# A change to a kernel

A Trainium2 kernel in raw Bass. Each change is traced through the code before it is run; then its result is given, and at the end why.

## The inputs

From the reference program:

~~~python
D_MODEL = 1024
BATCH = 1
SEQ = 128
DEPTH = 2
DEC_BATCH = 1
DEC_SEQ = 512
PAST_LEN = 256
GRID_W = 64
N_EVEN = (DEPTH + 1) // 2
N_ODD = DEPTH // 2
MIX_W = D_MODEL
HALF_W = MIX_W // 2
H_A = 4
DV_A = HALF_W // H_A
DK_A = DV_A // 2
GATE_RANK = 16
GLA_TAU = 16.0
GLA_CHUNK = 64
HD_B = 128
H_B = HALF_W // HD_B
KV_B = H_B // 2
HY_W = HALF_W
FILT_EMB = 33
FILT_BANDS = (FILT_EMB - 1) // 2
FILT_HID = 64
HY_MIN_DECAY = math.log(1e-2) / 1.5
HY_MAX_DECAY = math.log(1e-2) / 0.3
H_D = 4
V_D = HALF_W // H_D
NOPE_D = V_D
ROPE_D = NOPE_D // 2
Q_RANK = D_MODEL // 4
KV_RANK = D_MODEL // 8
FFN_H = -(-8 * D_MODEL // (3 * 256)) * 256
ROPE_THETA = 10000.0
Q_BLOCK = 128
EPS = 1e-6
EVEN_SIZES = [H_A * DK_A, H_A * DK_A, H_A * DV_A, H_A * DV_A, GATE_RANK, GATE_RANK, H_B * HD_B, KV_B * HD_B, KV_B * HD_B]
EVEN_SPLITS = [int(s) for s in np.cumsum(EVEN_SIZES)[:-1]]
IN_EVEN = sum(EVEN_SIZES)
ODD_SIZES = [3 * HY_W, Q_RANK, KV_RANK, ROPE_D]
IN_ODD = sum(ODD_SIZES)
~~~

The reference program's inputs, by name, type and shape:

~~~text
x_prompt: float32 [1, 128, 1024]
x_sample: float32 [1, 512, 1024]
state_gla_fwd: float32 [1, 1, 4, 64, 128]
state_gla_bwd: float32 [1, 1, 4, 64, 128]
cache_gqa_k: float32 [1, 1, 256, 2, 128]
cache_gqa_v: float32 [1, 1, 256, 2, 128]
cache_mla_ckv: float32 [1, 1, 256, 128]
cache_mla_kpe: float32 [1, 1, 256, 64]
c: float32 [1, 1024]
c_ctx: float32 [1024]
w_mod: float32 [2, 1024, 6144]
b_mod: float32 [2, 6144]
w_in_even: float32 [1, 1024, 2592]
w_gla_gate_f: float32 [1, 16, 256]
b_gla_gate_f: float32 [1, 256]
w_gla_gate_b: float32 [1, 16, 256]
b_gla_gate_b: float32 [1, 256]
g_gla_norm: float32 [1, 128]
g_gqa_q: float32 [1, 128]
g_gqa_k: float32 [1, 128]
w_out_even: float32 [1, 1024, 1024]
w_in_odd: float32 [1, 1024, 1984]
w_hy_conv: float32 [1, 3, 1536]
b_hy_conv: float32 [1, 1536]
hy_skip: float32 [1, 512]
w_filt1: float32 [1, 33, 64]
b_filt1: float32 [1, 64]
filt_freq: float32 [1, 64]
w_filt2: float32 [1, 64, 64]
b_filt2: float32 [1, 64]
w_filt3: float32 [1, 64, 1024]
g_mla_q: float32 [1, 256]
w_mla_qb: float32 [1, 256, 768]
g_mla_kv: float32 [1, 128]
w_mla_kvb: float32 [1, 128, 1024]
w_out_odd: float32 [1, 1024, 1024]
w_ffn_in: float32 [2, 1024, 5632]
w_ffn_out: float32 [2, 2816, 1024]
g_final: float32 [1024]
~~~

## The kernel

This version passes the check below. Parts that the changes do not touch are left out, as marked.

~~~python
from contextlib import ExitStack
import math
import numpy as np
import concourse.bass as bass
from concourse import mybir
F32 = mybir.dt.float32
F32R = mybir.dt.float32r
I8 = mybir.dt.int8
ACT = mybir.ActivationFunctionType
ALU = mybir.AluOpType
AX = mybir.AxisListType
P = 128
D = 1024
KD = D // P
LS, LP = 512, 128
T = LS + LP
TT = T // P
T1 = 384
T2 = T - T1
TS = T + 2
PAST = 256
NKEY = PAST + T
H_A, DK, DV = 4, 64, 128
HP = H_A // 2
H_B, KV_B, HD = 4, 2, 128
H_D, NOPE, ROPE, V_D = 4, 128, 64, 128
# ... lines 27 to 29 left out
HY = 512
# ... lines 31 to 93 left out
VEC = {}
# ... lines 95 to 99 left out
    VEC[_name] = _row
    _row += _n
NVEC = _row
U_EVEN = 0
N_EVEN_U = 11
def build_program(nc, i_, o_):
    ctx = ExitStack()
    with ctx:
        def sem(name):
            return ctx.enter_context(nc.semaphore(name))
        sb_at = {}
        place = [(nc.sbuf_base + 31) // 32 * 32]
        def sb(name, shape, dt=F32, at=None):
            size = int(np.prod(shape[1:])) * (1 if dt == I8 else 4)
            if at is None:
                at = place[0]
                place[0] = (at + size + 31) // 32 * 32
                assert place[0] <= nc.sbuf_usable_end, (name, place[0])
            sb_at[name] = at
            return nc.alloc_sbuf_tensor_at(name, shape, dt, offset=at)
        x = sb("x", [P, KD, T])
        hh_at = place[0]
        hin_a = [sb(f"in_a_{n}", [P, KD, TS], F32R) for n in ("high", "rest")]
        hlo_at = sb_at["in_a_rest"]
        ident = sb("ident", [P, P])
        ones = sb("ones", [P, P])
        vecs = sb("vecs", [P, NVEC])
# ... lines 127 to 135 left out
        ssq = sb("ssq", [P, T])
        sq = sb("sq", [P, 2, T])
        tmp = sb("tmp", [P, 2, T])
        hbuf = sb("hbuf", [P, 4, T], at=sb_at["sq"])
        perm = sb("perm", [P, 2, P])
        work_at = place[0]
# ... lines 142 to 145 left out
        phase_at = place[0]
        phase_end = nc.sbuf_usable_end
        def area(start, end):
            pos = [start]
            def take(name, shape, dt=F32):
                at = pos[0]
                t = sb(name, shape, dt, at=at)
                pos[0] = (at + int(np.prod(shape[1:])) * (1 if dt == I8 else 4) + 31) // 32 * 32
                assert pos[0] <= end, (name, pos[0] - end)
                return t
            return take
        ta = area(phase_at, phase_end)
        hin_b = [ta(f"in_b_{n}", [P, KD, TS], F32R) for n in ("high", "rest")]
        b_end = sb_at["in_b_rest"] + KD * TS * 4
        tokens = lambda pair: [t[:, :, 2:TS] for t in pair]
        hhi, hlo = tokens(hin_a)
        hhi_b, hlo_b = tokens(hin_b)
        gact = ta("gact", [P, 2, T])
        hidf = ta("hidf", [P, 2, T])
        ta = area(phase_at, phase_end)
# ... lines 166 to 168 left out
        ta = area(phase_at + 12 * 4 * HY, phase_end)
# ... lines 170 to 172 left out
        ta = area(sb_at["whi0"] + 4096, sb_at["modw0"] - TT * HY * 4)
# ... lines 174 to 188 left out
        ta = area(phase_at, phase_end)
# ... lines 190 to 199 left out
        ta = area(work_at, phase_at)
# ... lines 201 to 222 left out
        prob_at = 32768 + work_at
        ta = area(prob_at, phase_at)
# ... lines 225 to 235 left out
        gp = sb("gp", [P, 2, HY], at=phase_end // 32 * 32 - 4096)
        UW = 644
        CW = UW - 3
        ta = area(hh_at, sb_at["ident"])
        uh = ta("uh", [P, 12, UW])
        cq = ta("cq", [P, 2, T])
        kp = ta("kp", [P, T])
        ta = area(b_end, phase_end // 32 * 32 - 8192)
        ckv = ta("ckv", [P, NKEY])
        kpz = ta("kpz", [P, 2, NKEY])
        cachec = ta("cachec", [P, PAST // P, P])
        cachep = ta("cachep", [P, PAST // P, 2, ROPE])
        ckout = ta("ckout", [P, P + ROPE])
        x1c = sb("x1c", [P, 4, UW], at=sb_at["ssq"])
        gv, x0c = uh[:, 4:8], uh[:, 8:12]
        ta = area(work_at, sb_at["modw0"])
        gvt = ta("gvt", [P, TT, HY])
# ... lines 253 to 282 stand in the diff
        s_const = sem("constants_loaded")
        s_zero = sem("rows_zeroed")
        s_ones = sem("ones_set")
        vec_t = sem("vectors_transposed")
# ... lines 287 to 299 left out
        w_hi = sem("weights_high_ready")
        w_lo = sem("weights_rest_ready")
        unit_done = sem("unit_multiplied")
        unit_free = [sem(f"unit_evacuated{s}") for s in range(2)]
# ... lines 304 to 381 left out
        w_kpe = sem("rotary_key_weights_doubled")
        u_shift = sem("projections_shifted")
        pads = sem("pads_zeroed")
        c_mid = sem("conv_middle")
        c_ok = sem("conv_done")
        gv_ok = sem("gated_values")
        gv_t = sem("gated_values_transposed")
        gv_c = sem("gated_values_copied")
        h_ld = sem("hyena_loaded")
# ... lines 391 to 396 stand in the diff
        y_f = sem("hyena_out")
        y_hi = sem("hyena_high")
        y_lo = sem("hyena_rest")
        l_ld = sem("mla_cache_loaded")
        l_w = sem("mla_weights_loaded")
        l_t = sem("mla_cache_transposed")
        l_c = sem("mla_cache_copied")
        l_sq = sem("mla_squared")
        l_ss = sem("mla_summed")
        l_rs = sem("mla_rstd")
        l_n = sem("mla_normed")
        l_ot = sem("mla_out_transposed")
        l_oc = sem("mla_out_copied")
        l_sw = sem("mla_halves_swapped")
        l_rk = sem("mla_key_rotated")
        l_mm = sem("mla_projected")
        l_ev = sem("mla_copied")
        l_rq = sem("mla_queries_rotated")
# ... lines 415 to 423 left out
        N_FFN_U = sum(GROUPS) + KD * len(GROUPS)
        U_ODD = U_FFN0 + N_FFN_U
        U_OUT1 = U_ODD + 8
# ... lines 427 to 443 left out
        bctx = ExitStack()
        block = bctx.enter_context(nc.Block())
        def wcols(w, c0, n, kt=KD):
# ... lines 447 to 453 stand in the diff
            return qg[:, 2 * k:2 * k + 2] if k < 2 else kg[:, :, PAST:NKEY]
        @block.sync
        def _(sp):
            sp.dma_start(ident[:, :], i_["c_ident"]).then_inc(s_vec, 16)
            for t in range(TT):
                src = i_["x_sample"][0, t * P:(t + 1) * P] if t < LS // P else i_["x_prompt"][0]
                sp.dma_start(xin[:, t], src).then_inc(s_x[t], 16)
            sp.wait_ge(s_x[2], 16)
            for m in range(MOD_FIRST):
                src = i_["w_mod"][0, :, m * 256:(m + 1) * 256].rearrange("(k p) n -> p k n", p=P)
                sp.dma_start(mod_first[m][:, :].rearrange("p (k n) -> p k n", k=KD), src).then_inc(m_first[m], 16)
            sp.dma_start(dft[:, :, :], i_["c_dft"].rearrange("(t p) f -> p t f", p=P)).then_inc(s_const, 16)
            sp.dma_start(dftp[:, :], i_["c_dft_p"]).then_inc(s_const, 16)
            sp.dma_start(perm[:, :, :], i_["c_perm"]).then_inc(s_const, 16)
# ... lines 468 to 470 left out
            def mod_load(layer, m, s, wait=True):
                if wait:
                    sp.wait_ge(m_mm, 24 * layer + m - 1)
                src = i_["w_mod"][layer, :, bass.ds(m * 256, 256)].rearrange("(k p) n -> p k n", p=P)
                sp.dma_start(modw[s][:, :].rearrange("p (k n) -> p k n", k=KD), src).then_inc(m_w[s], 16)
            def w_load(u, s, src, kt, n, wait=True):
                if wait:
                    sp.wait_ge(w_lo, u - 1)
                sp.dma_start(raw[s][:, 0:kt * n].rearrange("p (k n) -> p k n", k=kt), src).then_inc(w_raw[s], 16)
# ... lines 480 to 526 left out
            def out_loads(u0, w, kt, with_mod=False):
                def body(i, last):
                    for j in range(2):
                        src = w[:, bass.ds(i * 256 + j * P, P)].rearrange("(k p) n -> p k n", p=P)
# ... lines 531 to 535 left out
            def ffn_loads(layer, u0, with_mod):
                t0 = 0
# ... lines 538 to 557 left out
            sp.dma_start(gcos[:, :, :], spilled[:, 0:4]).then_inc(g_in, 16)
            sp.dma_start(gsin[:, :, :], spilled[:, 4:8]).then_inc(g_in, 16)
            sp.dma_start(gp[:, :, :], spilled[:, 8:10]).then_inc(g_in, 16)
# ... lines 561 to 591 stand in the diff
            sp.wait_ge(at_lo, 40)
            out_loads(U_OUT1, i_["w_out_odd"][0], KD)
            ffn_loads(1, U_FFN1, False)
# ... lines 595 to 600 left out
        def _(pool):
# ... lines 602 to 604 left out
            pool.memset(ones[:, :], 1.0).then_inc(s_ones, 1)
# ... lines 606 to 611 left out
            def after(ins):
                n_step[0] += 1
                ins.then_inc(pool_step, 1)
                pool.wait_ge(pool_step, n_step[0])
            def level_diff(r):
# ... lines 617 to 620 left out
                for side, dst in enumerate((lvl_q[r % 3], lvl_k[r % 3])):
                    if side and h == 1:
                        continue
                    if side and r == 1:
                        pool.wait_ge(unit_done, N_EVEN_U)
# ... lines 626 to 674 left out
        def _(pe):
# ... lines 676 to 723 left out
            def norm_sum(q):
                pe.wait_ge(ssq_added, KD * (q + 1))
                pe.matmul(pm[:, 0:T1], ones[:, :], ssq[:, 0:T1], start=True, stop=True)
                pe.matmul(pt[:, 0:T2], ones[:, :], ssq[:, T1:T], start=True, stop=True).then_inc(ssq_sum, 1)
# ... lines 728 to 1057 left out
            def ffn_units(layer, q, u0, with_mod, h_in, hidden):
                def middle():
# ... lines 1060 to 1063 left out
                t0 = 0
                for gn in GROUPS:
                    def body(i, last):
                        for j in range(2):
                            first = t0 == 0 and isinstance(i, int) and i == 0 and j == 0
                            ring_unit(u0 + 2 * i + j, (u0 + j) // 2 + i, (u0 + j) % 2, KD, 256, *h_in,
                                      (h_lo, KD * q) if first else None, halves=True, lead=2,
                                      middle=middle if first else None)
# ... lines 1072 to 1077 left out
                    pairs(pe, gn, body, peel_first=t0 == 0)
                    if with_mod and t0 + gn == NF:
                        mod_tr(2 * NMOD - 1)
                    u0 += gn
                    final = layer == 1 and t0 + gn == NF
                    (last_out_units if final else out_units)(u0, gn, *hidden, (hid_lo, NF * layer + t0))
                    u0 += KD
                    t0 += gn
# ... lines 1086 to 1185 stand in the diff
        def _(act):
            n_step = [0]
            def after(ins):
                n_step[0] += 1
                ins.then_inc(act_step, 1)
                act.wait_ge(act_step, n_step[0])
            def inv_sqrt(dst, parts):
                for cols, src in parts:
                    ins = act.activation(dst[:, cols], src, ACT.Ln, bias=epst[:, :])
                after(ins)
                return act.activation(dst, dst, ACT.Exp, scale=-0.5)
            def vec(name, src, rows):
                r = VEC[name]
                act.dma_start(vrow[r:r + rows, 0:src.shape[-1]], src).then_inc(s_vec, 16)
# ... lines 1200 to 1215 left out
            act.dma_start(delta[:, :], i_["c_delta"].to_broadcast([P, HY])).then_inc(f_ld, 16)
# ... lines 1217 to 1489 left out
            def ffn_stage(layer, q, u0, nxt, hidden, h_out):
                t0 = 0
                for gn in GROUPS:
                    def body(i, last):
                        for j in range(2):
# ... lines 1495 to 1498 left out
                            act.wait_ge(g_pre, NF * layer + t0 + 2 * i + j + 1)
# ... lines 1500 to 1503 left out
                            act.wait_ge(hid_f, NF * layer + t0 + 2 * i + j + 1)
                            act.activation(hidden[:, bass.ds(2 * i + j, 1), :].rearrange("p a t -> p (a t)"), hidf[:, j],
                                           ACT.Copy).then_inc(hid_hi, 1)
# ... lines 1507 to 1520 left out
            def middle_taps(g, units):
                act.wait_ge(u_shift, units)
                if g:
                    act.wait_ge(c_ok, 4 * g)
                for n in range(4 * g, 4 * g + 4):
                    m = (n + 4) % 12
                    w = vecs[:, VEC["w_hy_conv"] + 12 + m:VEC["w_hy_conv"] + 13 + m]
# ... lines 1528 to 1595 stand in the diff
            out_stage(U_OUT1, 1024, (2048, NF // 2 + 1), 3, hin_a[0])
            ffn_stage(1, 3, U_FFN1, None, hhi_b, None)
        @block.vector
        def _(dve):
            n_step = [0]
            def after(ins):
                n_step[0] += 1
                ins.then_inc(dve_step, 1)
                dve.wait_ge(dve_step, n_step[0])
            dve.wait_ge(vec_t, 1)
            dve.tensor_copy(vecs[:, :], pt[:, 0:NVEC]).then_inc(vec_c, 1)
            dve.tensor_copy(bmod[:, :], pt[:, P:P + 96]).then_inc(vec_c, 1)
            def add_square(q, n):
                dve.wait_ge(sq_ready, KD * q + n + 1)
                if n == 0:
                    dve.tensor_copy(ssq[:, :], sq[:, 0]).then_inc(ssq_added, 1)
                else:
                    dve.wait_ge(ssq_added, KD * q + n)
                    dve.tensor_tensor(ssq[:, :], ssq[:, :], sq[:, n % 2], ALU.add).then_inc(ssq_added, 1)
# ... lines 1615 to 1991 left out
            def outer_taps(g):
                for n in range(4 * g, 4 * g + 4):
                    m = (n + 4) % 12
                    dst = (x1c, gv, x0c)[g][:, m % 4, 0:CW]
                    w = lambda tap: vecs[:, VEC["w_hy_conv"] + 12 * tap + m:VEC["w_hy_conv"] + 12 * tap + m + 1]
                    dve.wait_ge(c_mid, n + 1)
                    after(dve.scalar_tensor_tensor(dst, uh[:, m, 0:CW], w(0), dst, ALU.mult, ALU.add))
                    dve.scalar_tensor_tensor(dst, uh[:, m, 2:2 + CW], w(2), dst, ALU.mult, ALU.add).then_inc(c_ok, 1)
                    if g == 1:
                        dve.wait_ge(c_ok, n + 1)
                        dve.tensor_tensor(dst, dst, x1c[:, m % 4, 0:CW], ALU.mult).then_inc(gv_ok, 1)
            def odd_scaled(n):
                u = U_ODD + n
                s = u % 2
                p = sets[s]
                dve.wait_ge(unit_done, u + 1)
                if n == 0:
                    dve.wait_ge(rs_ready, 3)
                if n >= 2:
                    dve.wait_ge(u_shift, n - 1)
# ... lines 2012 to 2023 stand in the diff
                    for j, t in enumerate((ckv[:, PAST:NKEY], kp[:, :])):
                        dve.tensor_tensor(t[:, 0:T1], p[:, j, 2:2 + T1], rstd[:, 0, 0:T1], ALU.mult)
                        ins = dve.tensor_tensor(t[:, T1:T], t2[:, j], rstd[:, 0, T1:T], ALU.mult)
                ins.then_inc(unit_free[s], 1)
            for n in range(8):
# ... lines 2029 to 2047 stand in the diff
                dve.tensor_tensor(t4[0], a, gc[m], ALU.mult)
                dve.tensor_tensor(t4[1], b, gs[m], ALU.mult)
                dve.tensor_tensor(t4[2], a, gs[m], ALU.mult)
                after(dve.tensor_tensor(t4[3], b, gc[m], ALU.mult))
                dve.tensor_tensor(a, t4[0], t4[1], ALU.subtract)
                after(dve.tensor_tensor(b, t4[2], t4[3], ALU.add))
            def fold(i):
                r, r_, m, m_ = (spec[:, 4 * i + n] for n in range(4))
# ... lines 2056 to 2058 left out
                dve.tensor_tensor(m, m, m_, ALU.add).then_inc(y_ok, 1)
# ... lines 2060 to 2062 left out
            unfold(1)
            product(0, 1)
            fold(0)
            dve.wait_ge(y_ok, 1)
# ... lines 2067 to 2109 stand in the diff
                dve.tensor_tensor(kpz[rows, a, PAST:PAST + LS], rot2[rows, 0, :], rot2[rows, 1, :], ALU.add)
                ins = dve.tensor_copy(kpz[rows, a, PAST + LS:NKEY], kp[rows, LS:T])
            ins.then_inc(l_rk, 1)
            dve.wait_ge(l_rk, 1)
# ... lines 2114 to 2122 stand in the diff
            out_stage(1, 0, U_OUT1, 1024, 2048, 3, (hin_a, 1, 1))
            ffn_stage(1, 3, U_FFN1, None, False, (hhi_b, hlo_b), None)
            dve.wait_ge(fin_s, 1)
            after(dve.tensor_copy(rcol[:, 0:TT], ua[:, 1, 0:TT]))
            dve.wait_ge(fin_s, 2)
            dve.tensor_tensor(rcol[:, 0:TT], rcol[:, 0:TT], ub[:, 1, 0:TT], ALU.add).then_inc(fin_m, 1)
# ... lines 2129 to 2131 left out
            dve.tensor_copy(yout[:, 4, col], pt[:, 0:P]).then_inc(fin_c, 1)
# ... lines 2133 to 2145 left out
    arrays, ins, outs = {}, {}, []
    for name, a in [(n, np.ascontiguousarray(inputs[n])) for n in _INS] + list(host_constants().items()):
        arrays[f"in_{name}"] = a
        ins[name] = nc.dram_tensor(f"in_{name}", a.shape, mybir.dt.from_np(a.dtype), kind="ExternalInput").ap()
# ... lines 2150 to 2160 left out
~~~

## The check

Each version is built for the chip and then run in the instruction-level simulator with its race detector on. The run must end, and the outputs must be finite and agree with the reference within bounds. A version can fail by a data race, a semaphore race, a deadlock, NaN or inf, wrong values, a read of memory that it has not written, or a refusal by the build. The simulator fills memory that was never written with NaN and refuses most reads of bytes that still belong to an earlier tile.

## Change 1, to the kernel above

~~~diff
--- before.py
+++ after.py
@@ -253,30 +253,31 @@
         spec = ta("spec", [P, 9, HY])
         specp = ta("specp", [P, 2, HY])
         idft = ta("idft", [P, 4, LS])
-        idftp = ta("idftp", [P, 2, LP])
-        ta = area(hh_at, sb_at["cq"])
-        qn = ta("qn", [P, H_D, T])
-        qp = ta("qp", [P, 2, T])
-        kn = ta("kn", [P, H_D, NKEY])
-        dft2 = sb("dft2", [P, LS // P, LS], at=phase_at)
-        dftp2 = sb("dftp2", [P, 2 * LP], at=phase_at + 8192)
+        dft2 = ta("dft2", [P, LS // P, LS])
+        dftp2 = sb("dftp2", [P, 2 * LP], at=sb_at["spec"] + 8 * 4 * HY)
+        idftp = sb("idftp", [P, 2, LP], at=sb_at["ssq"])
         tp4 = sb("tp4", [P, 4, HY], at=phase_at + 10304)
+        qn = sb("qn", [P, H_D, T], at=sb_at["uh"])
+        qp = sb("qp", [P, 2, T], at=(sb_at["ckout"] + 4 * (P + ROPE) + 31) // 32 * 32)
+        kn = sb("kn", [P, H_D, NKEY], at=sb_at["modw0"])
         gc = [gcos[:, 0], gcos[:, 2], gfold[:, 0], gcos[:, 1]]
         gs = [gsin[:, 0], gsin[:, 2], gfold[:, 1], gsin[:, 1]]
         EVEN_OUT = ((8, 1), (3, 5))
         ODD_OUT = ((0, 2), (4, 6))
-        ta = area(work_at, prob_at)
-        vm = ta("vm", [P, NKEY // P, H_D * V_D])
-        wqb = ta("wqb", [P, 2, 768])
-        wkvb = ta("wkvb", [P, 1024])
+        vm = [gvt[:, t] for t in range(5)] + [gp[:, n] for n in range(2)]
+        ta = area(sb_at["in_b_rest"], b_end)
         rope2 = ta("rope2", [P, 2, LS])
         rot2 = ta("rot2", [P, 2, LS])
+        wqb = sb("wqb", [P, 2, 768], at=sb_at["in_b_rest"] + KD * TS * 2)
+        wkvb = sb("wkvb", [P, 1024], at=sb_at["wqb"] + 4 * 1536)
         yout = sb("yout", [P, TT, D], at=hh_at)
         ua = ctx.enter_context(nc.psum_tensor("ua", [P, 3, 512], F32))
         ub = ctx.enter_context(nc.psum_tensor("ub", [P, 3, 512], F32))
         pm = ctx.enter_context(nc.psum_tensor("pm", [P, 512], F32))
         pt = ctx.enter_context(nc.psum_tensor("pt", [P, 512], F32))
         sets = [ua, ub]
+        pairs_of_banks = [ua[:, 1:3, :], ub[:, 0:2, :]]
+        Y_BANKS, YP_BANKS = (0, 5, 6, 7), (1, 3, 4, 2)
         banks = [ua[:, 0], ua[:, 1], ua[:, 2], ub[:, 0], ub[:, 1], ub[:, 2], pm[:, :], pt[:, :]]
         s_x = [sem(f"x_loaded{t}") for t in range(TT)]
         s_vec = sem("vectors_loaded")
@@ -391,6 +392,7 @@
         h_li = sem("hyena_inverse_loaded")
         u_mm = sem("spectrum_multiplied")
         u_ev = sem("spectrum_copied")
+        u_rd = sem("spectrum_unfolded")
         y_ok = sem("spectra_product")
         yp_ok = sem("prompt_spectra_product")
         y_mm = sem("inverse_multiplied")
@@ -447,7 +449,8 @@
             return w[:, c0:c0 + n].rearrange("(k p) n -> p k n", p=P)
         EVEN_COLS = [(1536, 128), (0, 256), (256, 256), (512, 256), (768, 256), (1024, 256),
                      (1568, 256), (1824, 256), (2080, 256), (2336, 256), (1280, 256)]
-        ODD_COLS = [(0, 256), (256, 256), (512, 256), (768, 256), (1024, 256), (1280, 256), (1536, 256), (1792, 256)]
+        ODD_COLS = [(1536, 256), (1792, 256), (512, 256), (768, 256), (1024, 256), (1280, 256), (0, 256), (256, 256)]
+        CQ_U, CKV_U = 0, 1
         Z_U, QA_U, KA_U, VA_U, QG_U, KG_U, VG_U = 0, 1, 2, 3, 6, 8, 9
         RA_U = (5, 10)
         def head_pair(k):
@@ -561,31 +564,34 @@
             for n, (c0, w) in enumerate(ODD_COLS):
                 u = U_ODD + n
                 s = u % 2
-                if n < 7:
+                if n != CKV_U:
                     w_load(u, s, wcols(i_["w_in_odd"][0], c0, w), KD, w)
                 else:
                     sp.wait_ge(w_lo, u - 1)
                     dst = raw[s][:, :].rearrange("p (k n) -> p k n", k=KD)
                     sp.dma_start(dst[:, :, 0:192], wcols(i_["w_in_odd"][0], c0, 192)).then_inc(w_raw[s], 16)
                     sp.dma_start(dst[:, :, 192:256], wcols(i_["w_in_odd"][0], c0 + P, ROPE)).then_inc(w_kpe, 16)
-            sp.wait_ge(unit_done, U_ODD)
-            sp.dma_start(cachec[:, :, :], i_["cache_mla_ckv"][0, 0].rearrange("(t p) c -> p t c", p=P)).then_inc(l_ld, 16)
-            for a in range(2):
-                sp.dma_start(cachep[:, :, a, :], i_["cache_mla_kpe"][0, 0].rearrange("(t p) c -> p t c", p=P)
-                             ).then_inc(l_ld, 16)
+                if n == 2:
+                    sp.wait_ge(unit_done, U_ODD)
+                    sp.dma_start(cachec[:, :, :], i_["cache_mla_ckv"][0, 0].rearrange("(t p) c -> p t c", p=P)
+                                 ).then_inc(l_ld, 16)
+                    for a in range(2):
+                        sp.dma_start(cachep[:, :, a, :], i_["cache_mla_kpe"][0, 0].rearrange("(t p) c -> p t c", p=P)
+                                     ).then_inc(l_ld, 16)
+            sp.wait_ge(unit_done, U_OUT1 - 1)
+            sp.dma_start(dftp2[:, :], i_["c_dft_p"]).then_inc(h_ld, 16)
+            sp.dma_start(dft2[:, :, :], i_["c_dft"].rearrange("(t p) f -> p t f", p=P)).then_inc(h_ld, 16)
             sp.wait_ge(unit_done, U_OUT1)
-            sp.dma_start(dft2[:, :, :], i_["c_dft"].rearrange("(t p) f -> p t f", p=P)).then_inc(h_ld, 16)
-            sp.dma_start(dftp2[:, :], i_["c_dft_p"]).then_inc(h_ld, 16)
-            sp.dma_start(idft[:, :, :], i_["c_idft"].rearrange("(t p) f -> p t f", p=P)).then_inc(h_li, 16)
-            sp.dma_start(idftp[:, :, :], i_["c_idft_p"].rearrange("(t p) f -> p t f", p=P)).then_inc(h_li, 16)
-            sp.wait_ge(y_lo, 8)
+            sp.dma_start(wkvb[:, :], i_["w_mla_kvb"][0]).then_inc(l_w, 16)
             for k in range(2):
                 heads = i_["w_mla_qb"][0, k * P:(k + 1) * P].rearrange("p (h c) -> p h c", h=H_D)
                 sp.dma_start(wqb[:, k, 0:512].rearrange("p (h c) -> p h c", h=H_D), heads[:, :, 0:P]).then_inc(l_w, 16)
                 sp.dma_start(wqb[:, k, 512:768].rearrange("p (h c) -> p h c", h=H_D), heads[:, :, P:P + ROPE]
                              ).then_inc(l_w, 16)
-            sp.dma_start(wkvb[:, :], i_["w_mla_kvb"][0]).then_inc(l_w, 16)
             sp.dma_start(rope2[:, :, :], i_["c_rope"][:, 2:4]).then_inc(l_w, 16)
+            sp.dma_start(idft[:, :, :], i_["c_idft"].rearrange("(t p) f -> p t f", p=P)).then_inc(h_li, 16)
+            sp.wait_ge(gv_ok, 4)
+            sp.dma_start(idftp[:, :, :], i_["c_idft_p"].rearrange("(t p) f -> p t f", p=P)).then_inc(h_li, 16)
             sp.wait_ge(l_oc, 1)
             sp.dma_start(o_[6][0, 0], ckout[:, 0:P]).then_inc(out_st, 16)
             sp.dma_start(o_[7][0, 0], ckout[:, P:P + ROPE]).then_inc(out_st, 16)
@@ -1086,100 +1092,121 @@
             out_units(U_OUT0, KD, hhi, hlo, with_mod=True)
             ffn_units(0, 1, U_FFN0, True, hin_b, (hhi, hlo))
             pe.wait_ge(m_red, 2 * NMOD)
+            def latent_sum(m):
+                pe.wait_ge(l_sq, (2, 3)[m])
+                if m == 1:
+                    pe.wait_ge(l_rs, 1)
+                last = (1, 0)[m]
+                for dst, t0, t1 in ((pm, 0, T1), (pt, T1, T)):
+                    for j in range(last + 1):
+                        ins = pe.matmul(dst[:, 0:t1 - t0], ones[:, :], sq[:, j, t0:t1], start=j == 0, stop=j == last)
+                ins.then_inc(l_ss, 1)
+            def turn_cache():
+                pe.wait_ge(l_rs, 2)
+                pe.wait_ge(l_ld, 48)
+                for t in range(PAST // P):
+                    pe.transpose(pm[:, t * P:(t + 1) * P], cachec[:, t], ident[:, :])
+                    ins = pe.transpose(pm[:, (2 + t) * P:(3 + t) * P], cachep[:, t].rearrange("p a c -> p (a c)"),
+                                       ident[:, :])
+                ins.then_inc(l_t, 1)
+            def turn_latents():
+                pe.wait_ge(l_n, 2)
+                pe.wait_ge(l_c, 1)
+                pe.transpose(pm[:, 0:P], ckv[:, PAST + LS:NKEY], ident[:, :])
+                pe.transpose(pm[:, P:2 * P], kp[:, LS:T], ident[:, :]).then_inc(l_ot, 1)
+            def turn_gated(*tiles):
+                pe.wait_ge(gv_ok, 4)
+                for t in tiles:
+                    if t >= 2:
+                        pe.wait_ge(gv_c, t - 1)
+                    elif t == 0:
+                        pe.wait_ge(l_oc, 1)
+                    for c in range(4):
+                        if t < 4:
+                            src = gv[:, c, (t % 2) * 256:(t % 2) * 256 + 256].rearrange("p (i e) -> p e i", e=2)[:, t // 2]
+                        else:
+                            src = gv[:, c, LS + 1:LS + 1 + P]
+                        ins = pe.transpose((pm, pt)[t % 2][:, c * P:(c + 1) * P], src, ident[:, :])
+                    ins.then_inc(gv_t, 1)
+            odd_slots = {1: {2: lambda: latent_sum(0)}, 2: {2: lambda: latent_sum(1)},
+                         3: {1: turn_cache, 3: turn_latents},
+                         7: {1: lambda: turn_gated(0, 1), 2: lambda: turn_gated(2, 3), 3: lambda: turn_gated(4)}}
             for n in range(8):
                 unit(U_ODD + n, (U_ODD + n) % 2, KD, 256, *hin_b, ready=(h_lo, 2 * KD) if n == 0 else None,
-                     middle=(lambda: norm_sum(2)) if n == 0 else None, lead=2)
-            pe.wait_ge(unit_free[0], (U_OUT1 + 1) // 2)
+                     middle=(lambda: norm_sum(2)) if n == 0 else None, lead=2, slots=odd_slots.get(n, {}))
             pe.wait_ge(unit_free[1], U_OUT1 // 2)
-            for t in range(TT):
-                pe.wait_ge(gv_ok, 4)
-                for c in range(4):
-                    if t < 4:
-                        src = gv[:, c, (t % 2) * 256:(t % 2) * 256 + 256].rearrange("p (i e) -> p e i", e=2)[:, t // 2]
-                    else:
-                        src = gv[:, c, LS + 1:LS + 1 + P]
-                    ins = pe.transpose(banks[t][:, c * P:(c + 1) * P], src, ident[:, :])
-                ins.then_inc(gv_t, 1)
+            pe.wait_ge(h_ld, 32)
             pe.wait_ge(gv_c, TT)
-            pe.wait_ge(h_ld, 32)
             for n in range(2):
-                pe.matmul(banks[n], dftp2[:, n * P:(n + 1) * P], gvt[:, 4], start=True, stop=True).then_inc(u_mm, 1)
+                pe.matmul(banks[3 + n], dftp2[:, n * P:(n + 1) * P], gvt[:, 4], start=True, stop=True).then_inc(u_mm, 1)
             for n in range(8):
                 i, kind, odd = n // 4, n // 2 % 2, n % 2
+                if n == 3:
+                    pe.wait_ge(unit_free[0], (U_OUT1 + 1) // 2)
                 if n >= 6:
                     pe.wait_ge(u_ev, n - 5)
                 cols = slice(kind * 256 + i * P, kind * 256 + i * P + P)
                 for t in (2 * odd, 2 * odd + 1):
-                    ins = pe.matmul(banks[(n + 2) % 8], dft2[:, t, cols], gvt[:, t], start=t % 2 == 0, stop=t % 2 == 1)
+                    ins = pe.matmul(banks[(n + 5) % 8], dft2[:, t, cols], gvt[:, t], start=t % 2 == 0, stop=t % 2 == 1)
                 ins.then_inc(u_mm, 1)
-            pe.wait_ge(h_li, 32)
-            for i in range(2):
-                pe.wait_ge(y_ok, i + 1)
-                for c in range(4):
-                    ch = slice(c * P, (c + 1) * P)
-                    for odd, tiles in enumerate((EVEN_OUT[i], ODD_OUT[i])):
-                        for kind in range(2):
-                            ins = pe.matmul(banks[2 * c + odd][:, 0:256], spec[:, tiles[kind], ch],
-                                            idft[:, 2 * kind + i, odd * 256:(odd + 1) * 256],
-                                            start=i == 0 and kind == 0, stop=i == 1 and kind == 1)
-                    if i == 1:
-                        if c == 0:
-                            pe.wait_ge(yp_ok, 1)
-                        for m in range(2):
-                            ins = pe.matmul(banks[2 * c][:, 256:256 + LP], specp[:, m, ch], idftp[:, m],
-                                            start=m == 0, stop=m == 1)
-                        ins.then_inc(y_mm, 1)
-            pe.wait_ge(y_lo, 8)
-            pe.wait_ge(l_ld, 48)
-            for t in range(PAST // P):
-                pe.transpose(pm[:, t * P:(t + 1) * P], cachec[:, t], ident[:, :])
-                ins = pe.transpose(pm[:, (2 + t) * P:(3 + t) * P], cachep[:, t].rearrange("p a c -> p (a c)"), ident[:, :])
-            ins.then_inc(l_t, 1)
-            pe.wait_ge(l_sq, 2)
-            for a, (t0, t1) in enumerate(((0, T1), (T1, T))):
-                for m in range(2):
-                    ins = pe.matmul(ua[:, a, 0:t1 - t0], ones[:, :], sq[:, m, t0:t1], start=m == 0, stop=m == 1)
-            ins.then_inc(l_ss, 1)
-            pe.wait_ge(l_sq, 3)
-            for a, (t0, t1) in enumerate(((0, T1), (T1, T))):
-                ins = pe.matmul(ub[:, a, 0:t1 - t0], ones[:, :], sq[:, 0, t0:t1], start=True, stop=True)
-            ins.then_inc(l_ss, 1)
             pe.wait_ge(l_w, 96)
-            pe.matmul(pt[:, 0:LS], perm[:, 1, :], kp[:, 0:LS], start=True, stop=True).then_inc(l_sw, 1)
             pe.wait_ge(l_n, 2)
             pe.wait_ge(l_c, 1)
-            pe.transpose(pm[:, 0:P], ckv[:, PAST + LS:NKEY], ident[:, :])
-            pe.transpose(pm[:, P:2 * P], kp[:, LS:T], ident[:, :]).then_inc(l_ot, 1)
-            for n in range(6):
-                if n >= 2:
+            wv = wkvb[:, :].rearrange("p (h c) -> p h c", h=H_D)[:, :, P:2 * P]
+            for t in range(7):
+                if t < 2:
+                    pe.wait_ge(u_ev, 3 + t)
+                else:
+                    pe.wait_ge(l_ev, t - 1)
+                pe.matmul(banks[5 + 2 * (t % 2)], ckv[:, t * P:(t + 1) * P], wv, start=True, stop=True).then_inc(l_mm, 1)
+            pe.wait_ge(u_rd, 2)
+            pe.matmul(banks[6], perm[:, 1, :], kp[:, 0:LS], start=True, stop=True).then_inc(l_sw, 1)
+            for n in range(7, 17):
+                if n < 9:
+                    pe.wait_ge(u_ev, 6)
+                else:
                     pe.wait_ge(l_ev, n - 1)
-                elif n == 0:
-                    pe.wait_ge(l_n, 2)
-                for a, (t0, t1) in enumerate(((0, T1), (T1, T))):
-                    for k in range(2):
-                        w = wqb[:, k, n * P:(n + 1) * P]
-                        ins = pe.matmul(sets[n % 2][:, a, 0:t1 - t0], w, cq[:, k, t0:t1], start=k == 0, stop=k == 1)
+                b = pairs_of_banks[n % 2]
+                if n < 13:
+                    h = n - 7
+                    for a, (t0, t1) in enumerate(((0, T1), (T1, T))):
+                        for k in range(2):
+                            w = wqb[:, k, h * P:(h + 1) * P]
+                            ins = pe.matmul(b[:, a, 0:t1 - t0], w, cq[:, k, t0:t1], start=k == 0, stop=k == 1)
+                else:
+                    h = n - 13
+                    for a, (t0, t1) in enumerate(((0, 512), (512, NKEY))):
+                        ins = pe.matmul(b[:, a, 0:t1 - t0], wkvb[:, 256 * h:256 * h + P], ckv[:, t0:t1],
+                                        start=True, stop=True)
                 ins.then_inc(l_mm, 1)
-            for n in range(6, 10):
-                pe.wait_ge(l_ev, n - 1)
-                h = n - 6
-                for a, (t0, t1) in enumerate(((0, 512), (512, NKEY))):
-                    ins = pe.matmul(sets[n % 2][:, a, 0:t1 - t0], wkvb[:, 256 * h:256 * h + P], ckv[:, t0:t1],
-                                    start=True, stop=True)
-                ins.then_inc(l_mm, 1)
-            wv = wkvb[:, :].rearrange("p (h c) -> p h c", h=H_D)[:, :, P:2 * P]
-            for n in range(10, 17):
-                t = n - 10
-                pe.wait_ge(l_ev, n - 1)
-                pe.matmul(sets[n % 2][:, 0, :], ckv[:, t * P:(t + 1) * P], wv, start=True, stop=True).then_inc(l_mm, 1)
-            pe.wait_ge(l_ev, 17)
-            pe.wait_ge(l_rk, 1)
-            pe.wait_ge(l_oc, 1)
-            for g in range(2):
-                pe.matmul((pm, pt)[g][:, 0:LS], perm[:, 1, :], qp[:, g, 0:LS], start=True, stop=True).then_inc(l_sw, 1)
+                if n == 14:
+                    pe.wait_ge(l_ev, 13)
+                    for g in range(2):
+                        pe.matmul(banks[5 + 2 * g], perm[:, 1, :], qp[:, g, 0:LS], start=True, stop=True).then_inc(l_sw, 1)
+            pe.wait_ge(h_li, 32)
+            pe.wait_ge(y_ok, 2)
+            pe.wait_ge(yp_ok, 1)
+            for c in range(4):
+                ch = slice(c * P, (c + 1) * P)
+                if c == 1:
+                    pe.wait_ge(l_rq, 2)
+                    pe.wait_ge(l_rk, 1)
+                for odd in range(2):
+                    for i in range(2):
+                        for kind in range(2):
+                            tile = (EVEN_OUT, ODD_OUT)[odd][i][kind]
+                            pe.matmul(banks[Y_BANKS[c]][:, odd * 256:(odd + 1) * 256], spec[:, tile, ch],
+                                      idft[:, 2 * kind + i, odd * 256:(odd + 1) * 256],
+                                      start=i == 0 and kind == 0, stop=i == 1 and kind == 1)
+                if c == 0:
+                    pe.wait_ge(l_ev, 17)
+                for m in range(2):
+                    ins = pe.matmul(banks[YP_BANKS[c]][:, 0:LP], specp[:, m, ch], idftp[:, m], start=m == 0, stop=m == 1)
+                ins.then_inc(y_mm, 1)
             pe.wait_ge(l_rq, 2)
+            pe.wait_ge(y_f, 3)
             attention(1, lambda h, t: [qn[:, h, t], qp[:, h // 2, t]], lambda h, t: [kn[:, h, t], kpz[:, h % 2, t]],
-                      lambda h, t: vm[:, t, h * V_D:(h + 1) * V_D])
+                      lambda h, t: vm[t][:, h * V_D:(h + 1) * V_D])
             out_units(U_OUT1, KD, hhi_b, hlo_b)
             ffn_units(1, 3, U_FFN1, False, hin_a, (hhi_b, hlo_b))
         @block.scalar
@@ -1528,68 +1555,80 @@
                     b = vecs[:, VEC["b_hy_conv"] + m:VEC["b_hy_conv"] + m + 1]
                     act.activation((x1c, gv, x0c)[g][:, m % 4, 0:CW], uh[:, m, 1:1 + CW], ACT.Identity, bias=b,
                                    scale=w).then_inc(c_mid, 1)
+            def latent_scale(m):
+                act.wait_ge(u_shift, m + 1)
+                if m == 0:
+                    for j in range(2):
+                        act.activation(sq[:, j], cq[:, j], ACT.Square, scale=(2 * P) ** -0.5).then_inc(l_sq, 1)
+                else:
+                    act.activation(sq[:, 0], ckv[:, PAST:NKEY], ACT.Square, scale=P ** -0.5).then_inc(l_sq, 1)
+                act.wait_ge(l_ss, m + 1)
+                inv_sqrt(tmp[:, m], ((slice(0, T1), pm[:, 0:T1]), (slice(T1, T), pt[:, 0:T2]))).then_inc(l_rs, 1)
             for n in range(8):
                 u = U_ODD + n
                 s = u % 2
                 if n == 0:
+                    act.wait_ge(w_kpe, 16)
                     norm_scale(2)
                 if n + 2 < 8:
-                    if n + 2 == 7:
-                        act.wait_ge(w_kpe, 16)
                     w_high(u + 2, s, 2048)
                 if n == 0:
                     act.wait_ge(pads, 1)
                 act.wait_ge(unit_free[s], u // 2 + 1)
                 for j in range(2):
                     for v, (a, b) in enumerate(((0, LS), (LS, T))):
-                        if n < 6:
-                            t = uh[:, 2 * n + j, 1 + a + v:1 + b + v]
-                        elif n == 6:
+                        if n >= 2:
+                            t = uh[:, 2 * (n % 6) + j, 1 + a + v:1 + b + v]
+                        elif n == CQ_U:
                             t = cq[:, j, a:b]
                         else:
                             t = ckv[:, PAST + a:PAST + b] if j == 0 else kp[:, a:b]
                         ins = act.activation(t, t, ACT.Identity, bias=shifted[:, s, j, v:v + 1])
                 ins.then_inc(u_shift, 1)
-                if n in (3, 5, 6):
-                    middle_taps((n - 3 + 1) // 2, n + 1)
-            for t in range(TT):
-                act.wait_ge(gv_t, t + 1)
-                act.wait_ge(c_ok, 12)
-                act.activation(gvt[:, t], banks[t], ACT.Copy).then_inc(gv_c, 1)
+                if n < 2:
+                    latent_scale(n)
+                elif n == 2:
+                    act.wait_ge(l_ot, 1)
+                    act.activation(ckout[:, :], pm[:, 0:P + ROPE], ACT.Copy).then_inc(l_oc, 1)
+                elif n in (3, 5):
+                    if n == 3:
+                        act.wait_ge(l_n, 2)
+                    middle_taps((n - 3) // 2, n + 1)
+                elif n == 6:
+                    for t in range(TT):
+                        act.wait_ge(gv_t, t + 1)
+                        act.wait_ge(w_lo, U_OUT1)
+                        act.activation(gvt[:, t], (pm, pt)[t % 2][:, :], ACT.Copy).then_inc(gv_c, 1)
             for n in range(2):
                 act.wait_ge(u_mm, n + 1)
-                act.activation(specp[:, n], banks[n], ACT.Copy).then_inc(u_ev, 1)
+                act.activation(specp[:, n], banks[3 + n], ACT.Copy).then_inc(u_ev, 1)
+            middle_taps(2, 8)
             for n in range(4):
                 act.wait_ge(u_mm, 3 + 2 * n)
-                act.activation(spec[:, 2 * n + 1], banks[(2 + 2 * n) % 8], ACT.Copy).then_inc(u_ev, 1)
-            for n in range(8):
-                c, b = n // 2, n % 2
-                act.wait_ge(y_f, n + 1)
-                tok = slice(0, LS) if b == 0 else slice(LS, T)
-                act.activation(hhi_b[:, c, tok], tmp[:, n % 2, 0:tok.stop - tok.start], ACT.Copy).then_inc(y_hi, 1)
-            act.wait_ge(y_lo, 8)
-            for m in range(2):
-                act.activation(sq[:, m], cq[:, m], ACT.Square, scale=(2 * P) ** -0.5).then_inc(l_sq, 1)
-            act.wait_ge(l_ss, 1)
-            act.activation(sq[:, 0], ckv[:, PAST:NKEY], ACT.Square, scale=P ** -0.5).then_inc(l_sq, 1)
-            for n in range(2):
-                act.wait_ge(l_ss, n + 1)
-                inv_sqrt(tmp[:, n], ((slice(0, T1), sets[n][:, 0, 0:T1]),
-                                     (slice(T1, T), sets[n][:, 1, 0:T2]))).then_inc(l_rs, 1)
-            act.wait_ge(l_ot, 1)
-            act.activation(ckout[:, :], pm[:, 0:P + ROPE], ACT.Copy).then_inc(l_oc, 1)
+                act.activation(spec[:, 2 * n + 1], banks[(2 * n + 5) % 8], ACT.Copy).then_inc(u_ev, 1)
             for n in range(17):
                 act.wait_ge(l_mm, n + 1)
-                s = sets[n % 2]
-                if n < 6:
-                    dst = qn[:, n] if n < 4 else qp[:, n - 4]
-                    act.activation(dst[:, 0:T1], s[:, 0, 0:T1], ACT.Copy)
-                    ins = act.activation(dst[:, T1:T], s[:, 1, 0:T2], ACT.Copy)
-                elif n < 10:
-                    ins = act.activation(kn[:, n - 6], s[:, 0:2, :].rearrange("p b c -> p (b c)")[:, 0:NKEY], ACT.Copy)
+                b = pairs_of_banks[n % 2]
+                if n < 7:
+                    if n == 5:
+                        act.wait_ge(yp_ok, 1)
+                    ins = act.activation(vm[n], banks[5 + 2 * (n % 2)], ACT.Copy)
+                elif n < 13:
+                    if n == 7:
+                        act.wait_ge(c_ok, 12)
+                    if n == 11:
+                        act.wait_ge(y_ok, 1)
+                    dst = qn[:, n - 7] if n < 11 else qp[:, n - 11]
+                    act.activation(dst[:, 0:T1], b[:, 0, 0:T1], ACT.Copy)
+                    ins = act.activation(dst[:, T1:T], b[:, 1, 0:T2], ACT.Copy)
                 else:
-                    ins = act.activation(vm[:, n - 10], s[:, 0, :], ACT.Copy)
+                    if n == 13:
+                        act.wait_ge(y_ok, 2)
+                    ins = act.activation(kn[:, n - 13], b.rearrange("p b c -> p (b c)")[:, 0:NKEY], ACT.Copy)
                 ins.then_inc(l_ev, 1)
+            for c in range(4):
+                act.wait_ge(y_f, c + 1)
+                act.activation(hhi_b[:, c, :], tmp[:, c % 2], ACT.Copy).then_inc(y_hi, 1)
             attention(1, (NOPE + ROPE) ** -0.5, hhi_b)
             for u in (U_OUT1, U_OUT1 + 1):
                 ring_high(u, u // 2, u % 2, 1024)
@@ -2012,12 +2051,12 @@
                 dve.tensor_copy(shifted[:, s], p[:, 0:2, 0:2])
                 t2 = p[:, 2, :].rearrange("p (j t) -> p j t", j=2)
                 both = lambda a, b: rstd[:, :, a:b].to_broadcast([P, 2, b - a])
-                if n < 6:
-                    d = uh[:, 2 * n:2 * n + 2]
+                if n >= 2:
+                    d = uh[:, 2 * (n % 6):2 * (n % 6) + 2]
                     dve.tensor_tensor(d[:, :, 1:1 + T1], p[:, 0:2, 2:2 + T1], both(0, T1), ALU.mult)
                     dve.tensor_tensor(d[:, :, 1 + T1:1 + LS], t2[:, :, 0:LS - T1], both(T1, LS), ALU.mult)
                     ins = dve.tensor_tensor(d[:, :, 2 + LS:2 + T], t2[:, :, LS - T1:T2], both(LS, T), ALU.mult)
-                elif n == 6:
+                elif n == CQ_U:
                     dve.tensor_tensor(cq[:, :, 0:T1], p[:, 0:2, 2:2 + T1], both(0, T1), ALU.mult)
                     ins = dve.tensor_tensor(cq[:, :, T1:T], t2, both(T1, T), ALU.mult)
                 else:
@@ -2029,19 +2068,37 @@
                 odd_scaled(n)
                 if n < 6:
                     w_rest(U_ODD + n + 2, U_ODD % 2 if n % 2 == 0 else 1 - U_ODD % 2, 2048)
-                if n in (4, 6):
-                    outer_taps((n - 4) // 2)
+                if n == 1:
+                    dve.wait_ge(l_rs, 1)
+                    for m in range(2):
+                        g = vecs[:, VEC["g_mla_q"] + m:VEC["g_mla_q"] + m + 1]
+                        ins = dve.scalar_tensor_tensor(cq[:, m], cq[:, m], g, tmp[:, 0], ALU.mult, ALU.mult)
+                    ins.then_inc(l_n, 1)
+                elif n == 2:
+                    dve.wait_ge(l_rs, 2)
+                    g = vecs[:, VEC["g_mla_kv"]:VEC["g_mla_kv"] + 1]
+                    dve.scalar_tensor_tensor(ckv[:, PAST:NKEY], ckv[:, PAST:NKEY], g, tmp[:, 1], ALU.mult, ALU.mult
+                                             ).then_inc(l_n, 1)
+                    dve.wait_ge(l_t, 1)
+                    dve.tensor_copy(ckv[:, 0:PAST], pm[:, 0:PAST])
+                    for a in range(2):
+                        rows = slice(64 * a, 64 * a + 64)
+                        ins = dve.tensor_copy(kpz[rows, a, 0:PAST], pm[rows, PAST:2 * PAST])
+                    ins.then_inc(l_c, 1)
+                elif n in (3, 5):
+                    outer_taps((n - 3) // 2)
             outer_taps(2)
             t4 = [sq[:, 0, 0:HY], sq[:, 1, 0:HY], tmp[:, 0, 0:HY], tmp[:, 1, 0:HY]]
             def unfold(i):
                 even, even_s = spec[:, 4 * i + 1], spec[:, 4 * i + 3]
-                odd, odd_s = banks[(3 + 4 * i) % 8], banks[(5 + 4 * i) % 8]
+                odd, odd_s = banks[(6 + 4 * i) % 8], banks[(8 + 4 * i) % 8]
                 dve.wait_ge(u_ev, 4 + 2 * i)
                 dve.wait_ge(u_mm, 6 + 4 * i)
                 dve.tensor_tensor(spec[:, 4 * i], even, odd, ALU.add)
                 after(dve.tensor_tensor(spec[:, 4 * i + 2], even_s, odd_s, ALU.add))
                 dve.tensor_tensor(even, even, odd, ALU.subtract)
-                after(dve.tensor_tensor(even_s, odd_s, even_s, ALU.subtract))
+                dve.tensor_tensor(even_s, odd_s, even_s, ALU.subtract).then_inc(u_rd, 1)
+                dve.wait_ge(u_rd, i + 1)
             def product(i, upper):
                 a, b = spec[:, 4 * i + upper], spec[:, 4 * i + 2 + upper]
                 m = i + 2 * upper
@@ -2067,43 +2124,9 @@
             product(1, 0)
             product(1, 1)
             fold(1)
-            for n in range(8):
-                c, b = n // 2, n % 2
-                dve.wait_ge(y_mm, c + 1)
-                tok, at = (slice(0, LS), 0) if b == 0 else (slice(LS, T), LS + 1)
-                w = tok.stop - tok.start
-                sk = vecs[:, VEC["hy_skip"] + c:VEC["hy_skip"] + c + 1]
-                t_ = tmp[:, n % 2, 0:w]
-                dve.wait_ge(c_ok, 12)
-                if b == 0:
-                    parity = lambda v, e: v.rearrange("p (i e) -> p e i", e=2)[:, e]
-                    for e in range(2):
-                        ins = dve.scalar_tensor_tensor(parity(t_, e), parity(gv[:, c, 0:LS], e), sk,
-                                                       banks[2 * c + e][:, 0:256], ALU.mult, ALU.add)
-                    after(ins)
-                else:
-                    after(dve.scalar_tensor_tensor(t_, gv[:, c, at:at + w], sk, banks[2 * c][:, 256:256 + LP],
-                                                   ALU.mult, ALU.add))
-                dve.tensor_tensor(t_, t_, x0c[:, c, at:at + w], ALU.mult).then_inc(y_f, 1)
-                dve.wait_ge(y_hi, n + 1)
-                dve.tensor_tensor(hlo_b[:, c, tok], t_, hhi_b[:, c, tok].bitcast(F32), ALU.subtract).then_inc(y_lo, 1)
-            dve.wait_ge(l_t, 1)
-            dve.tensor_copy(ckv[:, 0:PAST], pm[:, 0:PAST])
-            for a in range(2):
-                rows = slice(64 * a, 64 * a + 64)
-                ins = dve.tensor_copy(kpz[rows, a, 0:PAST], pm[rows, PAST:2 * PAST])
-            ins.then_inc(l_c, 1)
-            dve.wait_ge(l_rs, 1)
-            for m in range(2):
-                g = vecs[:, VEC["g_mla_q"] + m:VEC["g_mla_q"] + m + 1]
-                ins = dve.scalar_tensor_tensor(cq[:, m], cq[:, m], g, tmp[:, 0], ALU.mult, ALU.mult)
-            ins.then_inc(l_n, 1)
-            dve.wait_ge(l_rs, 2)
-            g = vecs[:, VEC["g_mla_kv"]:VEC["g_mla_kv"] + 1]
-            dve.scalar_tensor_tensor(ckv[:, PAST:NKEY], ckv[:, PAST:NKEY], g, tmp[:, 1], ALU.mult, ALU.mult).then_inc(l_n, 1)
             dve.wait_ge(l_w, 96)
             dve.wait_ge(l_sw, 1)
-            dve.tensor_tensor(rot2[:, 0, :], pt[:, 0:LS], rope2[:, 1, :], ALU.mult)
+            dve.tensor_tensor(rot2[:, 0, :], banks[6], rope2[:, 1, :], ALU.mult)
             after(dve.tensor_tensor(rot2[:, 1, :], kp[:, 0:LS], rope2[:, 0, :], ALU.mult))
             for a in range(2):
                 rows = slice(64 * a, 64 * a + 64)
@@ -2114,9 +2137,30 @@
             for g in range(2):
                 dve.wait_ge(l_sw, 2 + g)
                 q = qp[:, g, 0:LS]
-                dve.tensor_tensor(rot2[:, g, :], (pm, pt)[g][:, 0:LS], rope2[:, 1, :], ALU.mult)
+                dve.tensor_tensor(rot2[:, g, :], banks[5 + 2 * g], rope2[:, 1, :], ALU.mult)
                 after(dve.tensor_tensor(q, q, rope2[:, 0, :], ALU.mult))
                 dve.tensor_tensor(q, q, rot2[:, g, :], ALU.add).then_inc(l_rq, 1)
+            dve.wait_ge(l_rq, 2)
+            def hyena_rest(c):
+                dve.wait_ge(y_hi, c + 1)
+                dve.tensor_tensor(hlo_b[:, c, :], tmp[:, c % 2], hhi_b[:, c, :].bitcast(F32), ALU.subtract).then_inc(y_lo, 1)
+            parity = lambda v, e: v.rearrange("p (i e) -> p e i", e=2)[:, e]
+            for c in range(4):
+                dve.wait_ge(y_mm, c + 1)
+                if c >= 2:
+                    dve.wait_ge(y_lo, c - 1)
+                sk = vecs[:, VEC["hy_skip"] + c:VEC["hy_skip"] + c + 1]
+                t_ = tmp[:, c % 2]
+                for e in range(2):
+                    dve.scalar_tensor_tensor(parity(t_[:, 0:LS], e), parity(gv[:, c, 0:LS], e), sk,
+                                             banks[Y_BANKS[c]][:, e * 256:(e + 1) * 256], ALU.mult, ALU.add)
+                after(dve.scalar_tensor_tensor(t_[:, LS:T], gv[:, c, LS + 1:T + 1], sk, banks[YP_BANKS[c]][:, 0:LP],
+                                               ALU.mult, ALU.add))
+                dve.tensor_tensor(t_[:, 0:LS], t_[:, 0:LS], x0c[:, c, 0:LS], ALU.mult)
+                dve.tensor_tensor(t_[:, LS:T], t_[:, LS:T], x0c[:, c, LS + 1:T + 1], ALU.mult).then_inc(y_f, 1)
+                if c >= 1:
+                    hyena_rest(c - 1)
+            hyena_rest(3)
             attention(1, (NOPE + ROPE) ** -0.5, (hhi_b, hlo_b))
             for u in (U_OUT1, U_OUT1 + 1):
                 w_rest(u, u % 2, 1024)
~~~

### Trace

1. Hunks in order.
- Buffers: `dft2` and `dftp2` move; `idftp` goes onto `ssq`, `qn` onto `uh`, `qp` after `ckout`, `kn` onto `modw0`; `vm` becomes `gvt` plus `gp`; `rope2`, `rot2`, `wqb`, `wkvb` go into `in_b_rest`.
- PSUM: `pairs_of_banks`, `Y_BANKS` and `YP_BANKS` are new. Semaphore: `u_rd` is new.
- `ODD_COLS` is reordered: cq is unit 0, ckv with the rotary key is unit 1, the hyena columns follow.
- SP: the split load (`w_raw` and `w_kpe`) moves from n=7 to n=1; cache and table loads move.
- PE: latent sums and transposes go into unit slots; spectra, projections and inverse are reordered.
- ACT: `w_kpe` is waited on at n=0; latent scaling, `vm`, `qn`, `kn` and the hyena high copies move.
- DVE: latent norms go into the unit loop; rotation precedes the hyena output.

2. Column order. n=2..7 write `uh` rows 2*(n%6) = 4, 6, 8, 10, 0, 2, with columns 512, 768, 1024, 1280, 0, 256, which agree. `middle_taps(0, 4)` reads m=4..7 (n=2,3), g=1 reads m=8..11 (n=4,5), g=2 reads m=0..3 (n=6,7, `u_shift` 8). The mapping holds.

3. Spectrum banks. The prompt uses 3 and 4. n=0..7 use 5,6,7,0,1,2,3,4, and n=6 and 7 wait for `u_ev` 1 and 2, the copies out of 3 and 4. ACT reads 5,7,1,3. `unfold(0)` reads 6 and 0, `unfold(1)` reads 2 and 4, matching n=1,3,5,7. U_ODD is 19 plus an even count (units 11+8, then 22 plus multiples of 8), so odd; n=7 is on `ua`, and `unit_free[0]` is waited on before bank 0 at n=3.

4. Projection and inverse banks. t=0 and 1 of the values take banks 5 and 7 after `u_ev` 3 and 4. Bank 6 follows `u_rd` 2. n=7 takes banks 3,4 and n=8 takes 1,2, after `u_ev` 6 and the earlier `u_rd` 2. Inverse c=0 takes 0 and, after `l_ev` 17, bank 1. c=1 waits for `l_rq` 2 and `l_rk` 1 before 5 and 6. Attention starts at `y_f` 3 while banks 7 and 2 may still be read; its bank use is left out.

5. Aliases. `x1c` is 4*644*4 = 10304 bytes from `ssq`, covering `sq` and `tmp[:, 0]`. ACT waits for `l_n` 2 before the first tap, which closes it against the latent scales. `idftp` in `ssq` waits for `gv_ok` 4, the last read of `x1c`. `qn` is 10240 bytes in rows 0..3 of `uh` (10304), after `c_ok` 12.

6. `in_b_rest`: `rope2` and `rot2` take bytes 0..8192, `wqb` 10272..16416, `wkvb` up to 20512 of 20544. `hlo_b` rows c=0..3 end at 4*2568 = 10272, so they meet only the rope tiles, and DVE waits for `l_rq` 2 first. The loads wait for `unit_done` U_OUT1.

7. Deadlock? ACT at n=0 needs `l_ss` 1 from PE in unit 1, whose weights come two units ahead. ACT at n=2 needs `l_ot` from unit 3; its weights were split at n=1, and DVE gives `l_n` 2 and `l_c` after `l_rs` 2, itself made by ACT at n=1. Later, `yp_ok` and `y_ok` 1, 2 precede DVE's rotation waits. No cycle shows.

8. `tmp` in the hyena output: c=2 waits for `y_lo` 1, which follows `y_hi` 1 and so ACT's copy of c=0. c=3 likewise.

9. The split load. SP at n=1 issues `dst[:, :, 0:192]` with `w_raw[s]` and `dst[:, :, 192:256]` with `w_kpe`. Which wait covers the reader of columns 192..255? The old code waited just before `w_high(u + 2, ...)` when n+2 was 7, the very split that read them. Now the split unit is U_ODD+1. The loop calls `w_high(u + 2, s, 2048)` for n=0..5, which is units U_ODD+2..U_ODD+7. Units U_ODD and U_ODD+1 are therefore split before the loop, as `ring_high(u, ...)` for U_OUT1 and U_OUT1+1 is issued ahead of its stage; the exact lines are left out.

10. The wait `act.wait_ge(w_kpe, 16)` stands inside the loop at n=0, ahead of `norm_scale(2)`. It comes after the prefetch split of U_ODD+1 on ACT's in-order queue, so it cannot hold that read back.

11. Could `w_raw[s]` cover it? It counts only the 192-column DMA. The Trainium skill's DMA page says two DMAs through the same engine are not ordered, and that the full completion semaphore is the ordering an author has. Besides, the `w_kpe` DMA is issued second. DVE's rest split of U_ODD+1 also lies outside its loop, which calls `w_rest(U_ODD + n + 2)`, and no printed DVE line waits for `w_kpe`.

12. Could the split of U_ODD+1 sit inside `norm_scale(2)`? That helper is left out. By name and by its wait on `norm_sum(2)` in the middle of unit 0 it serves the norm; nothing printed puts a weight split there.

13. Weighing: banks, aliases and the wait cycle trace clean. The one fault found is ACT's read of the `raw` slot's columns 192..255 of unit U_ODD+1, unordered with the DMA that increments `w_kpe`. It is an unordered access on every schedule, before any odd unit's output. The forecast is a data race on the raw weight buffer; the doubt is the left-out prefetch lines.

Verdict before the run: it fails with a data race (chance of passing: 32 in 100).

### Result

The version failed with a data race.

~~~text
RaceCondition: Single-core race (core 0)
READ(raw0_69) without proper synchronization with prior op WRITE(raw0_69) that updates rotary_key_weights_doubled to 16, but this READ only waited on rotary_key_weights_doubled >= 0. The prior op is SDMA packets on HWDGE queue of SP (qSPDynamicHW) engines 0,1,2,3,4,5,6,7,8,9,10,11,12,13,14,15 (#166 on engine 0).
Prior Instruction I-620 :  SP DMACopy out=[dt.float32@raw0_69_set+192:[[2048, 128], [256, 8], [1, 64]]] in=[dt.float32@in_w_in_odd_set+1920:[[1984, 128], [253952, 8], [1, 64]]] queue=qSPDynamicHW mode=Copy oob_is_err=True cce_op=AluOpType.bypass single_packet=False ant_dge_precooked=True  update:S[rotary_key_weights_doubled]+=16
Current Instruction I-11644 : ACT Activation wait:S[unit_multiplied]>=65 out=[dt.float32r@whi0_71_set:[[2048, 128], [1, 2048]]] in=[dt.float32@raw0_69_set:[[2048, 128], [1, 2048]], 0, 1, 0] func=ActivationFunctionType.Copy  update:S[weights_high_ready]++1
~~~

## Trying a fix

Steps 9 to 11 found it: `unit_multiplied` >= 65 dates ACT's `whi0` split, which saw `rotary_key_weights_doubled` >= 0 against I-620's 16. As the prefetch lines are left out, SP must land the `w_kpe` DMA before issuing the DMA that `w_raw[s]` counts.

~~~diff
--- before.py
+++ after.py
@@ -570,6 +570,7 @@
                     sp.wait_ge(w_lo, u - 1)
                     dst = raw[s][:, :].rearrange("p (k n) -> p k n", k=KD)
+                    sp.dma_start(dst[:, :, 192:256], wcols(i_["w_in_odd"][0], c0 + P, ROPE)).then_inc(w_kpe, 16)
+                    sp.wait_ge(w_kpe, 16)
                     sp.dma_start(dst[:, :, 0:192], wcols(i_["w_in_odd"][0], c0, 192)).then_inc(w_raw[s], 16)
-                    sp.dma_start(dst[:, :, 192:256], wcols(i_["w_in_odd"][0], c0 + P, ROPE)).then_inc(w_kpe, 16)
                 if n == 2:
                     sp.wait_ge(unit_done, U_ODD)
~~~

SP issues the 192-column DMA only after the 64 doubled columns have landed, so any reader that waits for `w_raw[s]` is ordered after both writes. Each semaphore keeps its count, and the new wait depends only on a DMA already issued, so it adds no cycle. The left-out split most likely waits for `w_raw[s]`. The remaining risk is a hidden second fault, chiefly in attention's banks after `y_f` 3; a pass is likelier than not. Chance of passing: 77 in 100.

The patched version passed the check.

The run confirms that with `sp.wait_ge(w_kpe, 16)` ahead of the 192-column DMA the race is gone and no other fault shows in the simulator; the patched version was not run on a chip. The patch cures the fault and keeps the new column order. It gives up the overlap of the unit's two loads and holds SP's queue for the first. That the split waits for `w_raw[s]` was a guess at left-out lines, which the pass supports. That is more order than the read needs: a wait for `w_kpe` on ACT before that split would also order it, though that was not run.

## Why change 1 failed

The deciding rule is from the Trainium skill's page on DMA: the writes of two DMAs are not ordered with each other, and a DMA's data is known to have landed once its own full completion count has arrived. So the count in `w_raw[s]` for the 192-column load does not show that the `w_kpe` load, issued after it, has landed.

In the kernel before the change the split unit was the eighth, and its `w_kpe` wait under `if n + 2 == 7:` stood directly before its `w_high`. A chip could copy stale weights for the rotary-key columns, so harm is possible there; not run.

The trace in hindsight. Steps 9 to 11 decided it.

Step 5 is incomplete in "covering `sq` and `tmp[:, 0]`": `x1c` is 10304 bytes, while `ssq`, `sq` and `tmp[:, 0]` are 2560 + 5120 + 2560 = 10240, so 64 bytes of `tmp[:, 1]` are covered too. The `l_n` 2 wait covers that read also.

Steps 9, 10 and 12 rested on left-out prefetch lines and on the unseen `norm_scale`. The message settles that the read came with `w_kpe` waited on only for >= 0.

No second fault was named, and the patched version's run showed none. That includes step 4's open point, the banks of attention after `y_f` 3, as far as the simulator checks it.

To carry over. When the bytes of one read arrive by several DMAs, check that the full count of each is waited for, directly or through another wait, before that read. A reordering can take the read out from behind such a wait, as when the moved unit becomes one of the first two of a loop that splits weights two units ahead, which are split before its first trip.
